# A change to a kernel

A Trainium2 kernel in raw Bass. Each change is traced through the code before it is run; then its result is given, and at the end why.

## The inputs

From the reference program:

~~~python
D_MODEL = 1024
BATCH = 1
SEQ = 256
DEPTH = 2
HEAD_DIM = 64
ROPE_THETA = 10000.0
A_Q_HEADS = 8
A_KV_HEADS = 2
A_WINDOW = 128
A_BLOCK = 128
B_Q_HEADS = 8
B_Q_RANK = 256
B_IDX_HEADS = 8
B_IDX_DIM = HEAD_DIM
B_TOPK_MAX = 256
B_QBLOCK = 128
C_HEADS = 16
C_BLOCK = 256
C_TOPK = 3
C_QCHUNK = 16
D_FF = 4 * D_MODEL
N_EVEN = (DEPTH + 1) // 2
N_ODD = DEPTH // 2
DN_ALPHA = (2 * DEPTH) ** 0.25
DN_BETA = (8 * DEPTH) ** -0.25
LN_EPS = 1e-5
RMS_EPS = 1e-6
AB_WIDTHS = (A_Q_HEADS * HEAD_DIM, A_KV_HEADS * HEAD_DIM, A_KV_HEADS * HEAD_DIM,
             B_Q_RANK, HEAD_DIM, HEAD_DIM, B_IDX_DIM, B_IDX_HEADS)
AB_IN_WIDTH = sum(AB_WIDTHS)
AB_MIX_WIDTH = (A_Q_HEADS + B_Q_HEADS) * HEAD_DIM
C_WIDTH = C_HEADS * HEAD_DIM
N_A_LAYERS = DEPTH // 2
N_B_LAYERS = DEPTH - N_A_LAYERS
HGRN_EXPAND = 128
HGRN_HEADS = D_MODEL // HGRN_EXPAND
HGRN_DK = HGRN_EXPAND
HGRN_DV = D_MODEL // HGRN_HEADS
HGRN_CHUNK = 64
MLA_HEADS = 16
MLA_NOPE = 128
MLA_ROPE = 64
MLA_V = 128
def setup_inputs(seed=0):
    out = dict(first_inputs(seed))
    for name, value in second_inputs(seed + 1).items():
        if name != "x":
            out[name + "_2"] = value
    return out
def setup_inputs(seed=0):
    import zlib
    import numpy as np
    out = dict(_drawn_inputs(seed))
    spreads = {}
    factors = {'ab_q_norm': 8.0,
     'ab_sinks': 6.295,
     'hgrn_norm_2': 3.351,
     'hgrn_g_norm_2': 4.693,
     'mla_norm_2': 8.0,
     'mla_q_norm_2': 8.0,
     'kv_in_norm_2': 8.0,
     'kv_norm_2': 8.0,
     'final_norm_2': 8.807,
     'mlp_norm_2': 4.258}
    for name, (base, spread) in spreads.items():
        noise = np.random.default_rng([zlib.crc32(name.encode()), seed]).standard_normal(out[name].shape)
        drawn = base * np.exp(spread * noise) if base else spread * noise
        out[name] = __import__('jax').numpy.asarray(drawn.astype(out[name].dtype))
    for name, factor in factors.items():
        out[name] = (out[name] * factor).astype(out[name].dtype)
    return out
~~~

## The kernel

This version passes the check below. Parts that the changes do not touch are left out, as marked.

~~~python
import math
import concourse.bass as bass
from concourse import mybir
from contextlib import ExitStack
D = 1024
SEQ = 256
P = 128
TT = SEQ // P
KT = D // P
HD = 64
D_FF = 4 * D
HEADS_A, KV_A, HEADS_B, HEADS_C = 8, 2, 8, 16
TOPK = min(256, SEQ // 4)
# ... lines 14 to 22 left out
SLOTS = 4
AB = 0
M0 = AB + 11
CU = M0 + 32
M1 = CU + 16
HG = M1 + 32
# ... lines 29 to 31 left out
UNITS = M3 + 32
# ... lines 33 to 41 left out
N_CONST = 4 + LEVELS
# ... lines 43 to 46 left out
def _parts(x, bits, n):
    out = []
    for _ in range(n - 1):
# ... lines 50 to 56 left out
ADAC = ADAW + 3 * D
GATE = ADAC + 3 * D
SCR = GATE + D
ARENA = SCR + 7424
START_BUFS = 4
def START_BUF(A, k):
    at = (ADAW, SCR, SCR + 2 * D, SCR + 4 * D)[k % START_BUFS]
    return A[:, at:at + 2 * D]
def two_block_kernel(nc, stream, ada_w, ada_b, x, x_t, pos, cols, ln_g, ln_b, sinks, g_norm, final_norm,
                     consts, rope_cols, rope_2, out, debug=None):
    f32, f32r, bf16 = mybir.dt.float32, mybir.dt.float32r, mybir.dt.bfloat16
    ALU = mybir.AluOpType
    ACT = mybir.ActivationFunctionType
    AX = mybir.AxisListType
    ctx = ExitStack()
    with ctx:
        def sb(name, shape, dt=f32):
            return ctx.enter_context(nc.sbuf_tensor(name, shape, dt))
        def sem(name):
            return ctx.enter_context(nc.semaphore(name))
        raw = sb("raw", [P, SLOTS, UNIT])
        w_hi = sb("w_hi", [P, SLOTS, UNIT], f32r)
        w_lo = sb("w_lo", [P, SLOTS, UNIT], f32r)
        X = sb("X", [P, TT, D])
# ... lines 81 to 83 left out
        A = sb("A", [P, ARENA])
# ... lines 85 to 94 left out
        silu_c = sb("silu_c", [P, KT])
# ... lines 96 to 110 left out
        B = [ctx.enter_context(nc.psum_tensor(f"bank{i}", [P, 512], f32)) for i in range(8)]
# ... lines 112 to 123 left out
        ada_acc, gate_r = arena(ADAC, 3 * D), arena(GATE, D)
# ... lines 125 to 129 left out
        def ada_part(part):
            return arena(ADAW + D * part, D)
        def adas_before(s_, k=0, part=0):
            return (2 * KT + 3 * KT * (s_ - 1) if s_ else 0) + (3 if s_ else 2) * k + part
        N = arena(SCR, TT, D)
        rows = arena(SCR + 2048, 2, D)
# ... lines 136 to 158 left out
        assert max(L_V + 4096, H_E + 1024, C_TMP + 1024, AB_MASK + 224) <= ARENA
# ... lines 160 to 165 left out
        raw_full = [sem(f"raw_full{i}") for i in range(SLOTS)]
        ld_start = [sem(f"ld_start{i}") for i in range(START_BUFS)]
        (hi_done, lo_done, unit_done, fill_done, fill_read, u_ready, v_step, y_done, y_read, rstd_ready,
         n_ready, pair_turned, pair_f, pair_ready, x_ready) = map(sem, (
            "hi_done", "lo_done", "unit_done", "fill_done", "fill_read", "u_ready", "v_step", "y_done", "y_read",
            "rstd_ready", "n_ready", "pair_turned", "pair_f", "pair_ready", "x_ready"))
        ld_adas = [sem(f"ld_ada{i}") for i in range(3)]
        (ld_const, ld_row, ld_gate, ld_level, ld_bias, ld_sink, ld_vec, ld_pos, ld_x, ld_xt, ld_gn, ld_rope2, ld_fn) = map(sem, (
            "ld_const", "ld_row", "ld_gate", "ld_level", "ld_bias", "ld_sink", "ld_vec", "ld_pos", "ld_x", "ld_xt", "ld_gn", "ld_rope2",
            "ld_fn"))
        (consts_ready, c_exp, ang_ready, trig_done, ada_used, gate_used, acc_zero, ada_col, col_ready, gate_ps, gate_read, turn_f,
         turn_ps, roped, s_done, max_done, exp_done, t_done, pt_done, pv_done, o_done) = map(sem, (
            "consts_ready", "c_exp", "ang_ready", "trig_done", "ada_used", "gate_used", "acc_zero", "ada_col", "col_ready", "gate_ps",
            "gate_read", "turn_f", "turn_ps", "roped", "s_done", "max_done", "exp_done", "t_done", "pt_done", "pv_done",
            "o_done"))
        (ix_ps, ix_relu, ix_used, chosen, e_done, silu_done, lb_in, lb_exp, lv_ps, lv_used, s01_done, ho_ps, ho_sq, ho_read, sq_done, half_ready, staged, o_ready,
         out_ready, stored, dumped, x_dbg) = map(sem, (
            "ix_ps", "ix_relu", "ix_used", "chosen", "e_done", "silu_done", "lb_in", "lb_exp", "lv_ps", "lv_used", "s01_done",
            "ho_ps", "ho_sq", "ho_read", "sq_done", "half_ready", "staged", "o_ready", "out_ready", "stored", "dumped", "x_dbg"))
        C_T = {"cq_ab": (R_lo[:, 4:6, :], R_lo[:, 6:8, :]), "cq": (hT_hi[:, 4:6, :], hT_lo[:, 4:6, :]),
               "ckv": (hT_hi[:, 6:8, :], hT_lo[:, 6:8, :])}
        def head(n):
            pp = A[:, HTF + 384 * (n % 2):][:, 0:384], A[:, HTF + 768 + 384 * (n % 2):][:, 0:384]
            if n < 8:
                kv = n // (HEADS_A // KV_A)
                return dict(qk=[(tile_at(AB_QK, n // 2), tile_at(AB_QK, 4 + kv), 64 * (n % 2), HD)],
                            v=[A[:, AB_TOK + 256 * t + 64 * kv:][:, 0:64] for t in range(TT)], dv=HD, mask="band",
                            scale=HD ** -0.5, sink=n, o=tile_at(AB_QK, n // 2), oc=64 * (n % 2), pp=pp,
                            units=(AB + 1, AB + 2, AB + 5 + n // 4))
            if n < 16:
                h = n - 8
                return dict(qk=[(tile_at(AB_QK, 8 + h // 2), tile_at(AB_QK, 6), 64 * (h % 2), HD)],
                            v=[A[:, AB_TOK + 256 * t + 128:][:, 0:64] for t in range(TT)], dv=HD, mask="chosen",
                            scale=HD ** -0.5, sink=None, o=tile_at(AB_QK, 8 + h // 2), oc=64 * (h % 2), pp=pp,
                            units=(AB + 1, AB + 3, AB + 4))
            if n < 32:
                h = n - 16
                q, k = 4 * (h // 4) + (h % 4) // 2, 4 * (h // 4) + 2 + (h % 4) // 2
                return dict(qk=[(tile_at(C_QK, q), tile_at(C_QK, k), 64 * (h % 2), HD)],
                            v=[A[:, C_V + D * t + 64 * h:][:, 0:64] for t in range(TT)], dv=HD, mask="causal",
                            scale=HD ** -0.5, sink=None, o=tile_at(C_QK, q), oc=64 * (h % 2), pp=pp,
                            units=(CU + h // 4, CU + 4 + 2 * (h // 4), CU + 5 + 2 * (h // 4)))
# ... lines 208 to 213 left out
        O_TILES = {"ab": [tile_at(AB_QK, j) for j in (0, 1, 2, 3, 8, 9, 10, 11)],
# ... lines 215 to 217 left out
        STAGE = {"ab": (TURNED, AB_TMP), "c": (TURNED, C_TMP), "hg": (HTF, HTF + 512), "la": (TURNED, TURNED),
                 "lb": (HTF, HTF + 512)}
        TURN_TO = {"ab": (hT_hi, hT_lo), "c": (hT_hi, hT_lo), "hg": (hT_hi, hT_lo), "la": (R_hi, R_lo),
                   "lb": (hT_hi, hT_lo)}
# ... lines 222 to 229 stand in the diff
            s, n_ = [], len(groups)
            for j, g in enumerate(groups):
                if j < n_ - 2:
                    s += [("down", u0 + j, g, j == 0)] + (after or {}).get(j, [])
            return s + [("last", u0 + n_ - 2, groups[-2:])]
        def ab_steps():
            cq = A[:, AB_CQ:AB_CQ + 512]
            s = [("angles",)] + fills(AB, "N", "h", "plain", [two(cq)])
            s += fills(AB + 1, "N", "h", "plain", [two(A[:, AB_TOK:AB_TOK + 512])])
            s += [("norm2", cq, AB), ("gate_sum",)]
            s += fills(AB + 2, "T", "h", "rope", [AB_TMP])
            s += [("turn2", cq, COL["ab_q"], "cq_ab", 0)]
            s += fills(AB + 3, "T", "h", "rope", [AB_TMP])
            rope = lambda tile: [("rope", AB_TMP, TURNED, AB_QK + 256 * tile, 512)]
            s += rope(4)
            f = fills(AB + 4, "T", "cq_ab", "rope", [AB_TMP] * 4)
            s += [f[0]] + rope(6) + [f[1]] + rope(12) + [("gate0",), f[2]] + rope(14) + [f[3]] + rope(8)
            s += fills(AB + 5, "T", "h", "rope", [AB_TMP]) + rope(10)
# ... lines 248 to 280 stand in the diff
                        n += 1
            s += rope(7)
            after = {25: 0, 28: 1, 31: 2}
            while n < 32 + LAG:
                s += [("head", n, 16, 32)]
                if n in after:
# ... lines 287 to 293 stand in the diff
            for j in range(4):
                s += fills(HG + 2 + j, "T", "h", "silu", [A[:, H_Q + 512 * j:H_Q + 512 * (j + 1)]])
            for j in range(4):
# ... lines 297 to 304 left out
            return s + downs(HG + 16, [0, 1, 2, 3])
        def mla_steps():
# ... lines 307 to 326 left out
            for n in range(32, 48 + LAG):
                s += [("head", n, 32, 48)]
                take = 2 if n % 2 else 1
                s, rest = s + rest[:take], rest[take:]
                if n in (43, 45, 47, 49):
                    s += turn_pair("la", (n - 43) // 2)
            assert not rest
            return s + downs(ML + 10, list(range(8)), {0: turn_pair("lb", 0) + turn_pair("lb", 1),
# ... lines 335 to 357 left out
        def _(sp):
            def load(u, s):
                sp.dma_start(raw[:, s, :], stream[u]).then_inc(raw_full[s], 16)
            def load_start(k):
                if k >= START_BUFS:
                    sp.wait_ge(ada_used, adas_before(0, k - START_BUFS + 1))
                sp.dma_start(START_BUF(A, k), ada_w[0, k, :, 0:2 * D]).then_inc(ld_start[k % START_BUFS], 16)
            sp.dma_start(vec[:, :], cols).then_inc(ld_vec, 16)
            sp.dma_start(rc[:, :], rope_cols).then_inc(ld_pos, 16)
            sp.dma_start(A[:, ANGLES:ANGLES + SEQ].bitcast(mybir.dt.int32), pos.partition_broadcast(P)).then_inc(ld_pos, 16)
            sp.dma_start(A[:, START_CONSTS:START_CONSTS + 4 * P], consts[:, 0:4 * P]).then_inc(ld_const, 16)
# ... lines 369 to 378 left out
            sp.wait_ge(ada_used, adas_before(0, KT))
            load(3, 3)
            for (k0, k1), buf in gate_bufs[:-1]:
                sp.dma_start(buf.rearrange("p (k n) -> p k n", n=D),
                             ada_w[0, k0:k1, :, 2 * D:3 * D].rearrange("k p n -> p k n")).then_inc(ld_gate, 16)
            with sp.Fori(1, UNITS // SLOTS) as i:
                for s in range(SLOTS):
                    sp.wait_ge(lo_done, SLOTS * i + (s + 1 - SLOTS))
                    load(SLOTS * i + s, s)
            for u in range(UNITS // SLOTS * SLOTS, UNITS):
                sp.wait_ge(lo_done, u + 1 - SLOTS)
                load(u, u % SLOTS)
            for t in range(TT):
                sp.wait_ge(out_ready, t + 1)
                sp.dma_start(out[t * P:(t + 1) * P, :], N[:, t, :]).then_inc(stored, 16)
            sp.wait_ge(stored, 16 * TT)
        @block.gpsimd
        def _(pool):
# ... lines 397 to 406 stand in the diff
            n = dict(fill=0, rope=0, turn=0, plain=0, e=0, pair=0, c=0, gates=0, y=0, norm=0, half=0, f=4, staged=0)
            held = {}
            ready = {}
# ... lines 410 to 422 left out
            def parts_of(u, kts):
                return [t_[:, u % SLOTS, :].rearrange("p (k n) -> p k n", k=kts) for t_ in (w_hi, w_lo)]
            def fill(u, part, parts, form, src, reader):
# ... lines 426 to 430 left out
                if u not in led:
# ... lines 432 to 436 left out
                    last = None
                    if form == "W":
                        t, h = part // 2, part % 2
                        for k in range(kts):
                            last = mm3(bank[:, :], hh[:, k, P * t:P * t + P], hl[:, k, P * t:P * t + P],
                                       wh[:, k, 512 * h:512 * h + 512], wl[:, k, 512 * h:512 * h + 512], k == 0,
                                       k == kts - 1)
                    else:
                        for a in range(1 if form == "Th" else 2):
                            o = bank[:, 256 * a:256 * a + 256]
                            for k in range(kts):
                                if u == 0 and a == 0 and k % 2 == 0:
                                    pe.wait_ge(pair_ready, k // 2 + 1)
                                if form == "N":
                                    at = P * a
                                    last = mm3(o, hh[:, k, at:at + P], hl[:, k, at:at + P], wh[:, k, 0:256],
                                               wl[:, k, 0:256], k == 0, k == kts - 1)
                                else:
                                    at = 256 * part + P * a
                                    last = mm3(o, wh[:, k, at:at + P], wl[:, k, at:at + P], hh[:, k, :], hl[:, k, :],
                                               k == 0, k == kts - 1)
                    last.then_inc(unit_done if part == parts - 1 else fill_done, 1)
# ... lines 459 to 463 left out
            def lead(units):
                for t in range(TT):
                    if t == 1:
                        groups(1)
                    for i, u in enumerate(units):
# ... lines 469 to 473 left out
                        for k in range(KT):
# ... lines 475 to 477 left out
                            last = mm3(B[b][:, 256 * t:256 * t + 256], hT_hi[:, k, at:at + P], hT_lo[:, k, at:at + P],
                                       wh[:, k, 0:256], wl[:, k, 0:256], k == 0, k == KT - 1)
                        if t == 1:
                            last.then_inc(unit_done, 1)
# ... lines 482 to 513 left out
            def groups(t, banks=None):
                n["norm"] += banks is None
                for j in range(2):
                    if banks is None and t == 1 and j == 0:
                        n["half"] += 1
                        pe.wait_ge(half_ready, n["half"])
# ... lines 520 to 561 left out
            def mlp(m, u0):
                f0, p0 = n["fill"], n["plain"]
                def up(k, kp, u, s):
# ... lines 565 to 571 left out
                    for a in range(2):
                        for kt in range(KT):
                            if isinstance(k, int) and k == 0 and a == 0 and kt % 4 == 0:
                                pe.wait_ge(pair_ready, n["pair"] - 1 + kt // 4)
                            last = mm3(B[(f0 + kp) % 2][:, 256 * a:256 * a + 256],
                                       wh[:, kt, P * a:P * a + P], wl[:, kt, P * a:P * a + P],
                                       hT_hi[:, kt, :], hT_lo[:, kt, :], kt == 0, kt == KT - 1)
                    last.then_inc(unit_done, 1)
# ... lines 580 to 617 left out
            for step in STEPS:
# ... lines 619 to 621 left out
                elif kind == "finish":
                    pe.wait_ge(ada_used, adas_before(a[0], KT))
# ... lines 624 to 639 left out
                elif kind == "turn2":
                    n["c"] += 1
                    pe.wait_ge(o_ready, n["c"])
# ... lines 643 to 648 left out
                elif kind == "index":
                    h = a[0]
                    if h == 0:
                        pe.wait_ge(*ready[(AB + 3, 0)])
                        pe.wait_ge(*ready[(AB + 4, 1)])
# ... lines 654 to 663 left out
                elif kind == "head":
                    k, first, last = a
# ... lines 666 to 679 left out
                elif kind == "turn":
                    name, j = a
                    tiles = O_TILES[name]
                    pe.wait_ge(o_done, {"ab": 4 * j + 4, "c": 20 + 4 * j, "la": 34 + 2 * j, "lb": 42 + 2 * j}[name])
# ... lines 684 to 686 left out
                elif kind in ("down", "last"):
                    u, g = a[0], a[1]
                    if kind == "down" and a[2]:
# ... lines 690 to 692 left out
                        if n["turned"] == "hg":
                            pe.wait_ge(ho_read, TT)
# ... lines 695 to 709 left out
                elif kind == "bound":
                    b, what, _, _, second, units = a
# ... lines 712 to 745 left out
                elif kind == "hg_out":
# ... lines 747 to 760 left out
                    m.then_inc(ho_ps, 1)
                elif kind == "turn_tile":
                    t = a[0]
                    pe.wait_ge(o_ready, n["c"] + 1)
# ... lines 765 to 771 left out
        def _(act):
            n = dict(fill=0, rope=0, pair=0, rstd=0, e=0, x=0, part=0, gates=0)
            def hi(u, s, k):
                act.wait_ge(raw_full[s], 16 * k)
                if not (isinstance(u, int) and u < SLOTS):
                    act.wait_ge(unit_done, u + (1 - SLOTS))
# ... lines 778 to 792 left out
            def normalise(t, rms):
# ... lines 794 to 797 left out
                act.activation(N[:, t, c], X[:, t, c], ACT.Identity, scale=rstd[:, t:t + 1], bias=bias).then_inc(n_ready, 1)
            def load_ada(s, k, part, i=0):
                act.wait_ge(ada_used, adas_before(s, k - 1, part + 1) if isinstance(i, int) else
                            3 * i + adas_before(s, k - 1, part + 1))
                src = ada_w[s, k + i] if isinstance(i, int) else ada_w[s, i + k]
                act.dma_start(ada_part(part), src[:, D * part:D * part + D]).then_inc(ld_adas[part], 16)
            def ada_begin(s):
                act.wait_ge(acc_zero, s + 2)
                act.dma_start(ada_acc[0:1, :], ada_b[s:s + 1, :]).then_inc(ld_bias, 16)
                for part in range(3):
                    act.wait_ge(ada_used, adas_before(s))
                    act.dma_start(ada_part(part), ada_w[s, 0, :, D * part:D * part + D]).then_inc(ld_adas[part], 16)
# ... lines 810 to 842 left out
            act.activation(silu_c[:, :], vec[:, 0:KT], ACT.Exp, scale=-1.0).then_inc(c_exp, 1)
            act.wait_ge(acc_zero, 1)
            act.dma_start(ada_acc[0:1, 0:2 * D], ada_b[0:1, 0:2 * D]).then_inc(ld_bias, 16)
# ... lines 846 to 850 left out
            for step in STEPS:
                kind, a = step[0], step[1:]
                if kind == "finish" and a[0] == 0:
# ... lines 854 to 863 left out
                    act.dma_start(buf, ada_w[0, k0, :, 2 * D:3 * D]).then_inc(ld_gate, 16)
# ... lines 865 to 869 left out
                elif kind in ("gate", "gate0"):
# ... lines 871 to 877 left out
                    if n["gates"] == 1:
                        act.dma_start(X[:, :, :], x.rearrange("(t p) d -> p t d", p=P)).then_inc(ld_x, 16)
# ... lines 880 to 924 left out
                    ins.then_inc(pair_f, 1)
                elif kind == "second":
                    for j in range(2):
# ... lines 928 to 935 stand in the diff
                    if h >= 2:
                        act.wait_ge(ix_used, h - 1)
                    act.activation(A[:, AB_IX + 384 * (h % 2):][:, 0:384], B[4 + h % 2][:, 0:384],
                                   ACT.Relu).then_inc(ix_relu, 1)
                elif kind == "head":
                    k, first, last = a
                    if k < last:
                        act.wait_ge(max_done, k + 1)
                        if k == first:
# ... lines 945 to 951 left out
                        if h["sink"] is not None:
# ... lines 953 to 956 left out
                    if first <= k - 2 < last:
# ... lines 958 to 972 left out
                elif kind == "rows":
# ... lines 974 to 977 left out
                    act.dma_start(rows[:, 0, :], ln_g[layer, j].partition_broadcast(P)).then_inc(ld_row, 16)
                    act.dma_start(rows[:, 1, :], ln_b[layer, j].partition_broadcast(P)).then_inc(ld_row, 16)
                elif kind == "final_row":
                    act.wait_ge(pair_turned, n["pair"] - 4)
                    act.dma_start(rows[:, 0, :], final_norm.partition_broadcast(P)).then_inc(ld_fn, 16)
                elif kind == "down":
                    ahead(a[0])
                elif kind == "bound":
                    b, what, last_unit, scales, second, _ = a
                    rms = b >= 4
                    act.wait_ge(pair_ready, n["pair"])
                    def square(t):
                        if what == "lnrms":
                            act.wait_ge(x_ready, TT * n["x"] + t + 1)
                        for h in range(2):
                            if what != "lnrms":
                                act.wait_ge(y_read, 4 * b + 2 * t + h + 1)
                            c = slice(512 * h, 512 * h + 512)
                            ins = act.activation(N[:, t, c], X[:, t, c], ACT.Square, accum_out=ss[:, t, h:h + 1])
                        ins.then_inc(sq_done, 1)
                    if what == "lnrms":
                        normalise(0, False)
                        square(0)
# ... lines 1001 to 1007 stand in the diff
                            square(1)
                        if what != "final":
# ... lines 1010 to 1015 left out
                            turned(2 * t + 1, 2 * t + 1, *scales)
                            ahead(last_unit - 1 + t)
                    SECOND = second
                    if a[0] < 4:
                        n["x"] += 1
                    if debug is not None:
                        act.wait_ge(x_dbg, a[0] + 1)
                        act.dma_start(debug[a[0]].rearrange("(t p) d -> p t d", p=P), X[:, :, :]).then_inc(dumped, 16)
                        act.wait_ge(dumped, 16 * (a[0] + 1))
                elif kind == "mlp":
                    mlp(a[0], a[1], a[2])
                elif kind == "hg_start":
                    act.wait_ge(pair_ready, n["pair"])
                    act.dma_start(A[:, H_E:H_E + LEVELS * P], consts[:, 4 * P:]).then_inc(ld_level, 16)
                    act.dma_start(gn_r, g_norm.partition_broadcast(P)).then_inc(ld_gn, 16)
                    act.dma_start(cosT[:, :], rope_2[:, 0, :]).then_inc(ld_rope2, 16)
                    act.dma_start(sinT[:, :], rope_2[:, 1, :]).then_inc(ld_rope2, 16)
# ... lines 1033 to 1040 left out
                elif kind == "hg_out":
                    t = a[0]
                    act.wait_ge(ho_ps, t + 1)
                    if t == 0:
                        act.wait_ge(lv_used, 2 * LEVELS)
                    else:
                        act.wait_ge(ho_read, t)
                    for i in range(2):
                        ins = act.activation(A[:, H_TMP + 512 * i:][:, 0:512], B[4 + 2 * t + i][:, :], ACT.Square)
                    ins.then_inc(ho_sq, 1)
# ... lines 1051 to 1058 left out
        def _(v):
            n = dict(step=0, plain=0, rope=0, pair=0, e=0, row=0, n=0, gates=0, x=0, y=0, sq=0, root=0, half=0, f=0, staged=0, u={})
# ... lines 1061 to 1094 left out
            def row_root(t, rms):
                link(v.bn_aggr(mv[:, t, :], bn[:, t, :, :]))
                variance(t, rms)
                ins = inverse_root(t, 1)
                if not rms:
                    link(ins)
                    ins = v.scalar_tensor_tensor(out=nmr[:, t:t + 1], in0=mv[:, t, 0:1], scalar=-1.0,
                                                 in1=rstd[:, t:t + 1], op0=ALU.mult, op1=ALU.mult)
                ins.then_inc(rstd_ready, 1)
                n["root"] += 1
            def split(f, hi, lo):
                n["pair"] += 1
                n["f"] += 1
                v.wait_ge(pair_f, n["f"])
                link(v.tensor_copy(hi, f))
                v.tensor_tensor(lo, f, hi, ALU.subtract).then_inc(pair_ready, 1)
# ... lines 1111 to 1114 left out
            def ada(s, k, part):
                c = slice(D * part, D * part + D)
                if s == 0 and part == 0:
                    v.wait_ge(ld_start[k % START_BUFS], 16 * (k // START_BUFS + 1))
                if s:
                    v.wait_ge(ld_adas[part], 16 * (KT * (s - 1) + k + 1))
                if k == 0:
                    v.wait_ge(ld_bias, 16 * (s + 1))
                else:
                    v.wait_ge(ada_used, adas_before(s, k - 1, part + 1))
                w = ada_part(part) if s else START_BUF(A, k)[:, c]
                v.scalar_tensor_tensor(out=ada_acc[:, c], in0=w, scalar=silu_c[:, k:k + 1], in1=ada_acc[:, c],
                                       op0=ALU.mult, op1=ALU.add).then_inc(ada_used, 1)
            def mlp(m, u0, s_ada):
# ... lines 1129 to 1140 left out
                if s_ada:
                    zero_acc()
                    v.wait_ge(ld_bias, 16 * (s_ada + 1))
                with v.Fori(0, LOOPS) as i:
                    for j in range(2):
                        square(2 * i + (2 + j), j, 4 * i + (st + 4 + 2 * j), 4 * i + D_unit(u0, j))
                        if s_ada and j == 0:
                            for part in range(3):
                                c = slice(D * part, D * part + D)
                                v.wait_ge(ld_adas[part], 16 * i + 16 * (KT * (s_ada - 1) + 1))
                                v.wait_ge(ada_used, 3 * i + adas_before(s_ada))
                                v.scalar_tensor_tensor(out=ada_acc[:, c], in0=ada_part(part),
                                                       scalar=silu_c[:, bass.ds(i, 1)], in1=ada_acc[:, c],
                                                       op0=ALU.mult, op1=ALU.add).then_inc(ada_used, 1)
# ... lines 1155 to 1162 left out
            def zero_acc():
                v.memset(ada_acc, 0.0).then_inc(acc_zero, 1)
            v.memset(ada_acc[:, 0:2 * D], 0.0).then_inc(acc_zero, 1)
# ... lines 1166 to 1198 left out
            def finish(s):
# ... lines 1200 to 1204 left out
                else:
# ... lines 1206 to 1210 left out
                    v.tensor_tensor(bi_c[:, :], tmp_c[:, 1, :], shift, ALU.add).then_inc(col_ready, 1)
            for step in STEPS:
# ... lines 1213 to 1221 left out
                elif kind == "gate_sum":
                    v.wait_ge(ld_gate, 16 * (len(gate_bufs) + 1))
                    for k in range(KT):
                        v.scalar_tensor_tensor(out=gate_r, in0=gate_w[k], scalar=silu_c[:, k:k + 1], in1=gate_r,
                                               op0=ALU.mult, op1=ALU.add).then_inc(gate_used, 1)
# ... lines 1227 to 1232 left out
                elif kind == "fill":
# ... lines 1234 to 1237 left out
                    if reader in ("silu", "forget", "gate"):
# ... lines 1239 to 1242 left out
                        link(v.tensor_scalar(e, e, 1.0, None, ALU.add))
# ... lines 1244 to 1253 left out
                        else:
                            f, k = A[:, H_F + 512 * dst:][:, 0:512], A[:, H_K + 512 * dst:][:, 0:512]
                            for q in range(2):
                                c, m = slice(256 * q, 256 * q + 256), 2 * dst + q
                                (link if q else mark)(v.tensor_scalar(
                                    f[:, c], e[:, c], lb_c[:, 1, m:m + 1], lb_c[:, 0, m:m + 1], ALU.mult, ALU.add))
                            v.tensor_scalar(k, f, -1.0, 1.0, ALU.mult, ALU.add).then_inc(silu_done, 1)
                elif kind == "rope":
# ... lines 1262 to 1274 left out
                    d, f, tb = A[:, dst:dst + w], A[:, tmp:tmp + w], A[:, turned_at:turned_at + w]
                    v.wait_ge(pair_ready, n["pair"])
                    mark(v.tensor_tensor(shape(d), shape(f), cos, ALU.mult))
# ... lines 1278 to 1285 stand in the diff
                    for t in range(TT):
                        link(v.bn_stats(bn[:, t, 0, :], c[:, t, :]))
                        link(v.bn_aggr(mv[:, t, :], bn[:, t, 0:1, :]))
# ... lines 1289 to 1291 left out
                    v.tensor_scalar(c[:, 1, :], c[:, 1, :], rstd[:, 1:2], None, ALU.mult).then_inc(o_ready, 1)
                elif kind == "turn2":
                    if a[3]:
                        v.wait_ge(unit_done, a[3])
                    split(cT_f, *C_T[a[2]])
                elif kind == "second":
                    split_tile(a[0], R_hi, R_lo)
                elif kind == "index":
# ... lines 1300 to 1305 left out
                    for t in range(TT):
                        c = slice(128 * t, 128 + 256 * t)
# ... lines 1308 to 1310 left out
                        else:
                            ins = v.scalar_tensor_tensor(out=score[:, c], in0=r, scalar=iw[:, t, h:h + 1],
                                                         in1=score[:, c], op0=ALU.mult, op1=ALU.add)
# ... lines 1314 to 1317 left out
                    if h == IDX_HEADS - 1:
                        for t in range(TT):
                            c = slice(256 * t, 256 * t + P)
                            link(v.tensor_tensor(score[:, c], score[:, c], causal_b[:, :], ALU.add))
                elif kind == "topk":
                    c = [slice(128 * t, 128 + 256 * t) for t in range(TT)]
# ... lines 1324 to 1335 left out
                elif kind == "head":
                    k, first, last = a
# ... lines 1338 to 1350 left out
                    if first <= k - 3 < last:
# ... lines 1352 to 1354 left out
                        if h["sink"] is not None:
                            link(v.tensor_tensor(sm[:, q, :], sm[:, q, :], sk[:, q, :], ALU.add))
# ... lines 1357 to 1361 left out
                elif kind == "turn":
                    name, j = a
                    at, c = STAGE[name][j % 2], slice(2 * j, 2 * j + 2)
                    split(two(A[:, at:at + 512]), *(t_[:, c, :] for t_ in TURN_TO[name]))
                elif kind == "bound":
                    b, what, last_unit, _, second, _ = a
                    if b == 0:
                        v.wait_ge(ld_x, 16)
                    def residual(t):
                        for h in range(2):
# ... lines 1372 to 1375 left out
                            y, c = B[4 + 2 * t + h], slice(512 * h, 512 * h + 512)
                            if b < 4:
                                ins = v.tensor_tensor(N[:, t, c], y[:, :], gate_r[:, c], ALU.mult)
                            else:
                                ins = v.tensor_tensor(X[:, t, c], y[:, :], X[:, t, c], ALU.add)
                            ins.then_inc(y_read, 1)
                            n["y"] += 1
                            v.wait_ge(y_read, n["y"])
# ... lines 1384 to 1390 stand in the diff
                        ins = (v.tensor_scalar(N[:, 1, 0:512], X[:, 1, 0:512], rstd[:, 1:2], None, ALU.mult) if rms else
                               v.tensor_scalar(N[:, 1, 0:512], X[:, 1, 0:512], mv[:, 1, 0:1], rstd[:, 1:2],
                                               ALU.subtract, ALU.mult))
                        n["half"] += 1
                        ins.then_inc(half_ready, 1)
                    def stage():
                        n["pair"] += 1
                        v.wait_ge(pair_turned, n["pair"] - 4)
                        for k in range(4):
                            ins = v.tensor_scalar(hTf[:, k, P:2 * P], B[2][:, P * k:P * k + P], a[3][0][:, k:k + 1],
                                                  a[3][1][:, k:k + 1], ALU.mult, ALU.add)
                        ins.then_inc(staged, 1)
                        n["staged"] += 1
                        v.wait_ge(staged, n["staged"])
                        c, q = slice(0, 4), slice(P, 2 * P)
                        link(v.tensor_copy(hT_hi[:, c, q], hTf[:, c, q]))
                        v.tensor_tensor(hT_lo[:, c, q], hTf[:, c, q], hT_hi[:, c, q], ALU.subtract).then_inc(pair_ready, 1)
                        c = slice(4, 8)
                        split(hTf[:, c, q], hT_hi[:, c, q], hT_lo[:, c, q])
                    def affine(t):
# ... lines 1411 to 1413 left out
                        link(v.tensor_tensor(X[:, t, :], N[:, t, :], rows[:, 0, :], ALU.mult))
                        v.tensor_tensor(X[:, t, :], X[:, t, :], rows[:, 1, :], ALU.add).then_inc(x_ready, 1)
# ... lines 1416 to 1420 left out
                    def square_root(t):
                        n["sq"] += 1
                        v.wait_ge(sq_done, n["sq"])
                        link(v.tensor_tensor(ve[:, t:t + 1], ss[:, t, 0:1], ss[:, t, 1:2], ALU.add))
                        link(v.tensor_scalar(ve[:, t:t + 1], ve[:, t:t + 1], 1.0 / D, RMS_EPS, ALU.mult, ALU.add))
                        inverse_root(t, 1).then_inc(rstd_ready, 1)
                        n["root"] += 1
                    if what == "lnrms":
                        residual(0)
                        row_root(0, False)
# ... lines 1431 to 1433 left out
                        row_root(1, False)
                        half(False)
                        square_root(0)
                        v.wait_ge(half_ready, n["half"])
                        normalised()
                        affine(1)
                        split_tile(0, hT_hi, hT_lo)
                        square_root(1)
                        half(True)
# ... lines 1443 to 1450 stand in the diff
                            half(b >= 4)
                        if t == 0 and b < 3:
                            finish(b + 1)
                        if t == 1 and what in ("ln", "rms"):
                            split_tile(0, hT_hi, hT_lo)
                    if what == "final":
                        v.wait_ge(half_ready, n["half"])
                        v.wait_ge(ld_fn, 16)
                        for t in range(TT):
                            normalised()
                            v.tensor_tensor(N[:, t, :], N[:, t, :], rows[:, 0, :], ALU.mult).then_inc(out_ready, 1)
                    elif what != "lnrms":
                        stage()
                    if what == "ln":
                        v.wait_ge(half_ready, n["half"])
                        for t in range(TT):
                            normalised()
                            affine(t)
                    elif what != "final":
                        n["n"] += TT
                    if debug is not None:
                        v.sem_inc(x_dbg, 1)
                elif kind == "mlp":
                    mlp(a[0], a[1], a[2])
                elif kind == "hg_start":
                    v.wait_ge(ld_level, 16)
                    link(v.tensor_copy(level_m[:, :, :], arena(H_E, LEVELS, P)))
                    l0, l1 = vec[:, COL["lb"]:COL["lb"] + KT], vec[:, COL["lb"] + KT:COL["lb"] + 2 * KT]
# ... lines 1479 to 1482 left out
                    link(v.tensor_tensor(tmp_c[:, 0, :], tmp_c[:, 2, :], tmp_c[:, 3, :], ALU.add))
                    link(v.reciprocal(tmp_c[:, 1, :], tmp_c[:, 0, :]))
                    link(v.tensor_tensor(lb_c[:, 0, :], tmp_c[:, 2, :], tmp_c[:, 1, :], ALU.mult))
                    link(v.tensor_scalar(lb_c[:, 1, :], lb_c[:, 0, :], -1.0, 1.0, ALU.mult, ALU.add))
# ... lines 1487 to 1519 left out
                elif kind == "hg_out":
# ... lines 1521 to 1525 left out
                    v.wait_ge(ho_sq, t + 1)
# ... lines 1527 to 1533 left out
                    ins.then_inc(ho_read, 1)
                    v.wait_ge(ho_read, t + 1)
                    v.tensor_tensor(o, o, gate, ALU.mult).then_inc(o_ready, 1)
def kernel(**inputs):
# ... lines 1538 to 1554 left out
    ab = g["ab_w_in"][0]
# ... lines 1556 to 1584 left out
    consts = [i == j, (i // 64 == j // 64) & ((i % 64 + 32) % 64 == j % 64)]
    consts = [m.astype(np.float32) for m in consts]
# ... lines 1587 to 1591 left out
    consts = np.stack(consts, axis=1).reshape(P, N_CONST * P)
# ... lines 1593 to 1622 left out
~~~

## The check

Each version is built for the chip and then run in the instruction-level simulator with its race detector on. The run must end, and the outputs must be finite and agree with the reference within bounds. A version can fail by a data race, a semaphore race, a deadlock, NaN or inf, wrong values, a read of memory that it has not written, or a refusal by the build. The simulator fills memory that was never written with NaN and refuses most reads of bytes that still belong to an earlier tile.

## Change 1, to the kernel above

~~~diff
--- before.py
+++ after.py
@@ -222,8 +222,6 @@
         def fills(u, form, src, reader, dsts):
             return [("fill", u, i, len(dsts), form, src, reader, d) for i, d in enumerate(dsts)]
         LAG = 3
-        def whole(s_, k):
-            return [("ada", s_, k, part) for part in range(3)]
         def turn_pair(name, j):
             return [("turn", name, j)]
         def downs(u0, groups, after=None):
@@ -248,33 +246,26 @@
             s += [("index", h) for h in range(3)]
             s += fills(AB + 6, "T", "h", "rope", [AB_TMP]) + rope(0)
             s += [("index", h) for h in range(3, IDX_HEADS)] + rope(2)
-            ada_parts = [("ada", 1, k, part) for k in range(5) for part in range(3)]
             for n in range(16 + LAG):
                 s += [("head", n, 0, 16)]
                 if n < TOPK // 8:
                     s += [("topk", n)]
                 if n == TOPK // 8 - 1:
                     s += [("chosen",)]
-                if n >= 1:
-                    s, ada_parts = s + ada_parts[:1], ada_parts[1:]
                 if n in (7, 11, 15):
                     s += turn_pair("ab", (n - 7) // 4)
-            s += ada_parts + turn_pair("ab", 3) + [("rows", 0, 0)]
-            return s + downs(AB + 7, [0, 1, 2, 3], {0: whole(1, 5), 1: whole(1, 6) + whole(1, 7)})
+            s += turn_pair("ab", 3) + [("rows", 0, 0)]
+            return s + downs(AB + 7, [0, 1, 2, 3])
         def c_steps():
             s = []
             for j in range(4):
                 s += fills(CU + j, "N", "h", "plain", [arena(C_V, TT, D)[:, :, 256 * j:256 * j + 256]])
-                if j >= 1:
-                    s += whole(3, j - 1)
             rope = lambda j: [("rope", C_TMP, TURNED, C_QK + 512 * j, 512)]
             n = 16
             for j in range(8):
                 s += fills(CU + 4 + j, "T", "h", "rope", [C_TMP])
                 if j:
                     s += rope(j - 1)
-                if j in (2, 4, 6):
-                    s += whole(3, 2 + j // 2)
                 if j >= 3:
                     for _ in range(2 if j > 3 else 1):
                         s += [("head", n, 16, 32)]
@@ -287,7 +278,7 @@
                     s += turn_pair("c", after[n])
                 n += 1
             s += turn_pair("c", 3) + [("rows", 1, 0)]
-            return s + downs(CU + 12, [0, 1, 2, 3], {0: whole(3, 6), 1: whole(3, 7)})
+            return s + downs(CU + 12, [0, 1, 2, 3])
         def hg_steps():
             value = lambda u, j: fills(u, "N", "h", "plain", [arena(H_V, TT, D)[:, :, 256 * j:256 * j + 256]])
             s = [("hg_start",)] + value(HG, 0) + value(HG + 1, 1)
@@ -397,10 +388,39 @@
             def split(u, s):
                 pool.wait_ge(hi_done, u + 1)
                 pool.tensor_tensor(w_lo[:, s, :], raw[:, s, :], w_hi[:, s, :], ALU.subtract).then_inc(lo_done, 1)
-            with pool.Fori(0, UNITS // SLOTS) as i:
-                for s in range(SLOTS):
-                    split(SLOTS * i + s, s)
-            for u in range(UNITS // SLOTS * SLOTS, UNITS):
+            def add_modulation(s, k):
+                for part in range(3):
+                    c = slice(D * part, D * part + D)
+                    pool.wait_ge(ld_adas[part], 16 * (KT * (s - 1) + k + 1))
+                    if k == 0:
+                        pool.wait_ge(ld_bias, 16 * (s + 1))
+                    else:
+                        pool.wait_ge(ada_used, adas_before(s, k - 1, part + 1))
+                    pool.scalar_tensor_tensor(out=ada_acc[:, c], in0=ada_part(part), scalar=silu_c[:, k:k + 1],
+                                              in1=ada_acc[:, c], op0=ALU.mult, op1=ALU.add).then_inc(ada_used, 1)
+                for part in range(3 if k + 1 < KT else 0):
+                    pool.wait_ge(ada_used, adas_before(s, k, part + 1))
+                    pool.dma_start(ada_part(part), ada_w[s, k + 1, :, D * part:D * part + D]).then_inc(ld_adas[part], 16)
+            def straight(first, last, modulation, after):
+                k = 0
+                for u in range(first, last):
+                    split(u, u % SLOTS)
+                    for _ in range(after.get(u, 0)):
+                        add_modulation(modulation, k)
+                        k += 1
+                assert k == KT
+            def rounds(first, last):
+                with pool.Fori(first // SLOTS, last // SLOTS) as i:
+                    for s in range(SLOTS):
+                        split(SLOTS * i + s, s)
+            down_ = lambda u: u // SLOTS * SLOTS
+            up_ = lambda u: -(-u // SLOTS) * SLOTS
+            straight(0, up_(M0), 1, {M0 - 1: KT})
+            rounds(up_(M0), down_(CU))
+            straight(down_(CU), up_(M1), 3, {CU + 7: 1, CU + 8: 1, CU + 9: 1, CU + 10: 1, CU + 11: 1, CU + 12: 1,
+                                             CU + 13: 1, CU + 14: 1})
+            rounds(up_(M1), down_(UNITS))
+            for u in range(down_(UNITS), UNITS):
                 split(u, u % SLOTS)
         @block.tensor
         def _(pe):
@@ -928,8 +948,6 @@
                         if j == 0:
                             act.wait_ge(pair_ready, n["pair"])
                         turned(2 + j, 2 * a[0] + j, *SECOND)
-                elif kind == "ada" and a[1] + 1 < KT:
-                    load_ada(a[0], a[1] + 1, a[2])
                 elif kind == "index":
                     h = a[0]
                     act.wait_ge(ix_ps, h + 1)
@@ -1001,7 +1019,7 @@
                         normalise(1, False)
                         rms = True
                     for t in range(TT):
-                        if b >= 4:
+                        if b >= 4 and t == 0:
                             square(t)
                         normalise(t, rms)
                         if what == "lnrms" and t == 0:
@@ -1278,8 +1296,6 @@
                     v.wait_ge(turn_ps, r + 1)
                     link(v.tensor_tensor(shape(tb), shape(B[2][:, 0:w]), sin, ALU.mult))
                     v.tensor_tensor(d, d, tb, ALU.add).then_inc(roped, 1)
-                elif kind == "ada":
-                    ada(a[0], a[1], a[2])
                 elif kind == "norm2":
                     c = two(a[0])
                     v.wait_ge(fill_read, n["u"][a[1]])
@@ -1384,7 +1400,7 @@
                             if b < 4:
                                 link(v.scalar_tensor_tensor(out=X[:, t, c], in0=X[:, t, c], scalar=ALPHA, in1=N[:, t, c],
                                                             op0=ALU.mult, op1=ALU.add))
-                            if b < 4:
+                            if b < 4 or t == 1:
                                 (link if h else mark)(v.bn_stats(bn[:, t, h, :], X[:, t, c]))
                     def half(rms):
                         v.wait_ge(rstd_ready, n["root"])
@@ -1443,8 +1459,8 @@
                         stage()
                     for t in range(TT if what != "lnrms" else 0):
                         residual(t)
-                        if b < 4:
-                            row_root(t, False)
+                        if b < 4 or t == 1:
+                            row_root(t, b >= 4)
                         else:
                             square_root(t)
                         if t == 1:
~~~

### Trace

1. The diff, in order.
 - `whole` goes, with every `("ada", ...)` step in `ab_steps` and `c_steps`.
 - `pool` gains `add_modulation`, `straight` and `rounds`. They touch `ada_part`, `ada_acc`, `silu_c`, `ld_adas`, `ld_bias`, `ada_used`, and the splits' `hi_done`/`lo_done`.
 - `act` loses its "ada" branch (loads for k >= 1).
 - `act` in "bound": `square(t)` for b >= 4 only at t = 0. It touches `N[:, 1]`, `ss[:, 1]`, `sq_done`.
 - `v` loses its "ada" branch.
 - `v` in `residual`: `bn_stats` also at t = 1 for b >= 4, into `bn[:, 1]`.
 - `v` main loop: `row_root(1, True)` replaces `square_root(1)` for b >= 4.

2. Does the Pool still split every unit once, in order? AB = 0, M0 = 11, CU = 43, M1 = 59. `straight(0, 12, ...)` does units 0 to 11. `rounds(12, 40)` is Fori(3, 10), units 12 to 39. `straight(40, 60, ...)` does 40 to 59, and `rounds(60, down_(UNITS))` and the tail do the rest. `split` increments `lo_done` once per unit, so SP's `wait_ge(lo_done, ...)` still means the same unit. First `after`: {10: 8}, so k ends at 8. Second: keys 50 to 57, eight ones, k ends at 8. Both asserts hold.

3. The counts of `ada_used`. `adas_before(1)` = 16, `adas_before(2)` = 40, `adas_before(3)` = 64, `adas_before(3, 8)` = 88. Modulation 0 is still done by `v`, 16 increments. The Pool adds 24 for s = 1 (17 to 40), `v` in `mlp` adds 24 for s = 2 (41 to 64), the Pool adds 24 for s = 3 (65 to 88). The PE's `finish` waits for 16, 40, 64 and 88, all reached.

4. First trip, s = 1, k = 0. `act` in `ada_begin(1)` waits `acc_zero` 3, loads the bias row, waits `ada_used` 16 and loads three parts. The Pool waits `ld_adas[part]` 16 and `ld_bias` 32, then runs its instruction, giving 17, 18, 19. Then part 0's reload waits `adas_before(1, 0, 1)` = 17, part 1's 18, part 2's 19. Each buffer is overwritten only after its reader completed. k = 1 waits `ld_adas` 32 and `ada_used` 17, 18, 19, which orders the read-modify-write of each `ada_acc` slice. Middle, k = 4: `ld_adas` 80, `ada_used` 26 to 28 (16 + 9 + part + 1). Last, k = 7: `ld_adas` 128, `ada_used` 35 to 37, no reload, ending at 40.

5. Could different increments meet one wait? `ld_adas[part]` is now raised by DMAs from ACT and from the Pool. The Trainium skill's DMA page warns that two DMAs in flight on one semaphore can satisfy a wait early. Each reload follows a Pool instruction that waited for the previous full count, so only one is in flight per part. `ada_begin(2)` waits `ada_used` 40, after the Pool's last read; `ada_begin(3)` waits 64. `ada_used` changes engines at 16, 40 and 64. The Pool's increment 17 needs ACT's DMA, issued after 16. `v`'s 41 sits behind `v.wait_ge(ada_used, 3 * i + adas_before(s_ada))`, 40 at i = 0. The Pool's 65 needs a DMA issued after 64. No wait value can be reached by a mixture.

6. Is `silu_c` ready for the Pool, which waits on no semaphore of its writer? `v`'s own modulation 0 read it, and those reads produced `ada_used` 16. ACT waited for that before the DMA whose `ld_adas` the Pool waits on. The chain closes. The zeroed `ada_acc` and its bias are covered the same way: `ld_bias` follows `acc_zero`.

7. Does the zeroing for the next modulation, or a reader of `ada_acc`, lose protection because `v` no longer does the accumulation? The PE reads after `pe.wait_ge(ada_used, adas_before(a[0], KT))`, a semaphore count, not `v`'s queue order. `v` in `finish` uses the PE's result before the `zero_acc` in `mlp`. The remaining `zero_acc` and gate lines are left out. They follow the same completed total, so nothing printed there depends on who added.

8. Can the Pool stall in a cycle? At s = 1 it stops after unit 10. It needs `ada_begin(1)`, whose call is left out; the old steps consumed its loads from head n = 1. The PE's heads and `downs` use units up to 10, all split by then. Unit 11, M0's first, is needed after the bound whose `finish(1)` waits for 40, and the Pool reaches 40 without unit 11. At s = 3 the Pool stops after unit 50. The old steps took k = 0 after fill CU + 1, so its load is issued earlier in program order. Each modulation then needs only its own DMAs. The last follows unit 57, then 58 is split, and `finish(3)` in bound 2 waits for 88. No printed wait on the path to a modulation requires a later split. No cycle.

9. Is the arena region held for longer? Previously ada work also ran through `downs` in both blocks, and `finish` at the bound waits for the total. The Pool's last access is before 40 and 88, so anything later that reuses ADAW is behind the PE's wait.

10. Operands of the new Pool instructions: fp32 SBUF [128, 1024], a [P, 1] scalar, no PSUM. The Pool page requires waits when another core's partitions are read; here each core uses its own partitions, and waits exist anyway. The new DMA has no cast or transpose, HBM to SBUF, 128 partitions. Whether `scalar_tensor_tensor` is accepted on GpSimd is something the Trainium skill does not say; this stays a small build risk.

11. The RMS bounds. `sq_done` for b >= 4 is raised once by `square(0)` and awaited once by `square_root(0)`. For "lnrms" (b = 3), ACT still does `square(0)` and `square(1)`, and `v` calls `square_root` for both. The counts agree from bound to bound. `rstd_ready` rises once in `row_root` and `n["root"]` too, as `square_root` did, so `half(True)` waits for the right value.

12. Values at t = 1. `X[:, 1, c]` is written and awaited by `v.wait_ge(y_read, n["y"])`, then `bn_stats` over 512 columns, `mark` for h = 0 and `link` for h = 1. `row_root` aggregates both. `variance(t, rms)` is left out in body but takes the rms flag, and `if not rms` skips only `nmr`. Mean square from mean and variance equals the old sum over D if that flag does as named.

13. Does removing `square(1)` free a race on `N[:, 1]`? `square(1)` only used it as scratch. `half` now writes `N[:, 1, 0:512]` after `y_done`-based residual reads, and ACT's `normalise` follows `rstd_ready`. ACT no longer writes that half as scratch, so there is one writer fewer. ACT's read of X[:, 1] follows `rstd_ready`, which comes after both X writes. Closed.

14. Weighing. No counted wait is short, every moved buffer has a completion chain, and the statistics change keeps its semaphores balanced. The riskiest new access is the Pool's DMA over `ada_part(part)`, closed by `pool.wait_ge(ada_used, adas_before(s, k, part + 1))`. The remaining doubt is acceptance of the Pool instruction and the unseen bodies of `variance` and of the `ada_begin` callers. The forecast is a pass.

Verdict before the run: it passes the check (chance of passing: 82 in 100).

### Result

The version was refused by the build.

~~~text
ValueError: I-156: Engine Pool is invalid for TensorScalarPtr instruction. Must be DVE. A scalar_tensor_tensor runs only on the Vector engine (DVE), and the compiler refuses the program. Use nc.vector.scalar_tensor_tensor
  line 386, in two_block_kernel: @block.gpsimd
  line 418, in _: straight(0, up_(M0), 1, {M0 - 1: KT})
  line 409, in straight: add_modulation(modulation, k)
  line 399, in add_modulation: pool.scalar_tensor_tensor(out=ada_acc[:, c], in0=ada_part(part), scalar=silu_c[:, k:k + 1],
~~~

## Trying a fix

Step 10 left this as a doubt. I-156 refuses `pool.scalar_tensor_tensor` in `add_modulation`, reached at line 399 from `straight(0, up_(M0), 1, {M0 - 1: KT})`. The repair keeps Pool accumulation: `tensor_scalar` scales the loaded part, then `tensor_tensor` adds it, with a counted wait between them.

~~~diff
--- before.py
+++ after.py
@@ -171,4 +171,5 @@
             "rstd_ready", "n_ready", "pair_turned", "pair_f", "pair_ready", "x_ready"))
         ld_adas = [sem(f"ld_ada{i}") for i in range(3)]
+        ada_scaled = sem("ada_scaled")
         (ld_const, ld_row, ld_gate, ld_level, ld_bias, ld_sink, ld_vec, ld_pos, ld_x, ld_xt, ld_gn, ld_rope2, ld_fn) = map(sem, (
             "ld_const", "ld_row", "ld_gate", "ld_level", "ld_bias", "ld_sink", "ld_vec", "ld_pos", "ld_x", "ld_xt", "ld_gn", "ld_rope2",
@@ -397,6 +398,8 @@
                     else:
                         pool.wait_ge(ada_used, adas_before(s, k - 1, part + 1))
-                    pool.scalar_tensor_tensor(out=ada_acc[:, c], in0=ada_part(part), scalar=silu_c[:, k:k + 1],
-                                              in1=ada_acc[:, c], op0=ALU.mult, op1=ALU.add).then_inc(ada_used, 1)
+                    pool.tensor_scalar(ada_part(part), ada_part(part), silu_c[:, k:k + 1], None,
+                                       ALU.mult).then_inc(ada_scaled, 1)
+                    pool.wait_ge(ada_scaled, 3 * (KT * (s // 2) + k) + part + 1)
+                    pool.tensor_tensor(ada_acc[:, c], ada_acc[:, c], ada_part(part), ALU.add).then_inc(ada_used, 1)
                 for part in range(3 if k + 1 < KT else 0):
                     pool.wait_ge(ada_used, adas_before(s, k, part + 1))
~~~

The fused instruction is gone, and `tensor_tensor` already runs on the Pool. The new count runs 1 to 24 for s = 1 and 25 to 48 for s = 3, while `ada_used` still rises once per part. Each reload follows the add, which follows the scaling. The main risk is that the build refuses a pointer scalar on the Pool for `tensor_scalar` too; a smaller one is a fault in the left-out `variance` or `ada_begin` callers. Chance of passing: 77 in 100.

The patched version stopped with an error in the simulator.

~~~text
RuntimeError: Attempt to update semaphore #123 ld_ada0 in software dma but it must start at 0 and instead its value is 16
~~~

### A second try, on top of the first

The first fault is gone: the build accepted the Pool's scaling and addition. The message shows a second fault, which it hid. A software DMA, one that the Pool issues, must find its semaphore at 0 at first use, but `ld_ada0` stands at 16. `ada_begin(1)` on ACT loads part 0 with `.then_inc(ld_adas[part], 16)`; the Pool waits for that 16, adds k = 0, then issues its first reload on the same semaphore, a line the change added. `ld_ada1` and `ld_ada2` have the same slip. The reloads need semaphores of their own, one per part. Yet `mlp` on `v` waits for 144 at i = 0 for s = 2, which counts seven reloads. So the Pool, after each reload lands, passes its 16 on to `ld_adas[part]`, and every other count stays as it was.

~~~diff
--- before.py
+++ after.py
@@ -172,4 +172,5 @@
         ld_adas = [sem(f"ld_ada{i}") for i in range(3)]
         ada_scaled = sem("ada_scaled")
+        ld_more = [sem(f"ld_more{i}") for i in range(3)]
         (ld_const, ld_row, ld_gate, ld_level, ld_bias, ld_sink, ld_vec, ld_pos, ld_x, ld_xt, ld_gn, ld_rope2, ld_fn) = map(sem, (
             "ld_const", "ld_row", "ld_gate", "ld_level", "ld_bias", "ld_sink", "ld_vec", "ld_pos", "ld_x", "ld_xt", "ld_gn", "ld_rope2",
@@ -393,4 +394,7 @@
                 for part in range(3):
                     c = slice(D * part, D * part + D)
+                    if k:
+                        pool.wait_ge(ld_more[part], 16 * ((KT - 1) * (s // 2) + k))
+                        pool.sem_inc(ld_adas[part], 16)
                     pool.wait_ge(ld_adas[part], 16 * (KT * (s - 1) + k + 1))
                     if k == 0:
@@ -404,5 +408,5 @@
                 for part in range(3 if k + 1 < KT else 0):
                     pool.wait_ge(ada_used, adas_before(s, k, part + 1))
-                    pool.dma_start(ada_part(part), ada_w[s, k + 1, :, D * part:D * part + D]).then_inc(ld_adas[part], 16)
+                    pool.dma_start(ada_part(part), ada_w[s, k + 1, :, D * part:D * part + D]).then_inc(ld_more[part], 16)
             def straight(first, last, modulation, after):
                 k = 0
~~~

Each new semaphore starts at 0 and only Pool DMAs raise it: 16 to 112 for s = 1, 128 to 224 for s = 3. `ld_adas` still reaches 128 before `ada_begin(2)`, 256 before `ada_begin(3)`, and 384 at the end. Its Pool increments follow the counted load and precede the next ACT load through `ada_used`. The risks are a refusal of `sem_inc` by 16 on a semaphore that ACT's DMAs also raise, and a fault in unseen code on the RMS path. Chance of passing: 72 in 100.

The patched version passed the check.

The pass confirms that the Pool can accumulate both modulations with a scaling and an addition, and that the statistics change agrees with the reference beside it; the patched version was not run on a chip. The patch cures both faults. It gives up the fused multiply-add: each part takes two instructions with a wait between, and the Pool passes the reload counts on to `ld_adas`.

## Why change 1 failed

Two rules decide the case. The build accepts `scalar_tensor_tensor` only on the Vector engine, and before the change every printed one stood on `v`. A semaphore that a software DMA raises must be 0 at that DMA's first use, as the Trainium skill's page on DMA also says. Before the change every printed load on `ld_adas` was issued by ACT, so no software DMA met a used count.

The build refuses this version, so no program exists and nothing reaches a chip.

The trace in hindsight. Step 10 went wrong. It cleared dtype, memory and partitions, then left the acceptance of `scalar_tensor_tensor` on GpSimd as "a small build risk". The deciding question was thus seen, but weighed as small with nothing in support.

The printed code gave a warning. Every other printed `scalar_tensor_tensor` is on `v`, and the only compute instruction that the old Pool block issued was `pool.tensor_tensor`. This does not prove a refusal, but it makes the instruction the first risk.

Step 5 missed the second fault. It saw that DMAs from ACT and from the Pool raise `ld_adas[part]` and asked only whether two could be in flight together, not what value the first Pool DMA finds. Step 14 named that DMA as the riskiest access, but for its overwriting of the buffer.

Step 13 says `half` "now" writes `N[:, 1, 0:512]`; it did so before the change. The recounted numbers in steps 2 to 5 hold. The patched version kept the statistics change of steps 11 and 12 and the Pool's place in the split order, and passed with both.

To carry over. When a change moves an instruction to another engine, check that this very operation exists on the new engine before tracing its waits; that `tensor_tensor` builds on the Pool says nothing of `scalar_tensor_tensor`, which the build accepts only on the Vector engine. When a DMA moves to the Pool, check too that its semaphore is still 0 at its first use.
